# A change to a kernel

A Trainium2 kernel in Tile. Each change is traced through the code before it is run; then its result is given, and at the end why.

## The inputs

From the reference program:

~~~python
D_MODEL = 2048
BATCH = 1
SEQ = 256
DEPTH = 2
GRID_W = 64
CTX_LEN = 256
D_MIX = D_MODEL
SGU_WIDTH = D_MIX // 2
SGU_GROUPS = 8
SGU_GROUP_DIM = SGU_WIDTH // SGU_GROUPS
CHUNK = 128
ATTN_WIDTH = D_MIX - SGU_WIDTH
HEAD_DIM = 128
N_Q_HEADS = ATTN_WIDTH // HEAD_DIM
N_KV_HEADS = 2
KV_WIDTH = N_KV_HEADS * HEAD_DIM
Q_BLOCK = 128
ROPE_THETA = 10000.0
EPS = 1e-6
SPLIT_POINTS = (
    SGU_WIDTH,
    2 * SGU_WIDTH,
    3 * SGU_WIDTH,
    3 * SGU_WIDTH + ATTN_WIDTH,
    3 * SGU_WIDTH + ATTN_WIDTH + KV_WIDTH,
    3 * SGU_WIDTH + ATTN_WIDTH + 2 * KV_WIDTH,
)
KV_START = SPLIT_POINTS[3]
KV_END = SPLIT_POINTS[5]
D_IN = SPLIT_POINTS[5] + ATTN_WIDTH
DEPTH_2 = 4
N_MIXERS = 4
N_SSD = (DEPTH_2 + 3) // 4
N_FOX = (DEPTH_2 + 2) // 4
N_MLA = (DEPTH_2 + 1) // 4
N_S5 = DEPTH_2 // 4
ALPHA = (2.0 * DEPTH_2) ** 0.25
BETA = (8.0 * DEPTH_2) ** -0.25
LN_EPS = 1e-5
RMS_EPS = 1e-6
SSD_EXPAND = 2
SSD_D_INNER = SSD_EXPAND * D_MODEL
SSD_HEADDIM = 64
SSD_GROUPS = 8
def setup_inputs(seed=0):
    out = dict(first_inputs(seed))
    for name, value in second_inputs(seed + 1).items():
        if name != "x":
            out[name + "_2"] = value
    return out
def setup_inputs(seed=0):
    import zlib
    import numpy as np
    out = dict(_drawn_inputs(seed))
    spreads = {}
    factors = {'ctx': 5.32,
     'norm_w': 8.0,
     'b_mod': 6.511,
     'b_sgu': 8.0,
     'v_norm_w': 8.0,
     'q_norm_w': 8.0,
     'k_norm_w': 8.0,
     'ssd_conv_b_2': 200.0,
     'ssd_d_2': 200.0,
     'ssd_norm_w_2': 64.0,
     'mla_q_norm_2': 8.0,
     'mla_kv_norm_2': 8.0,
     's5_lambda_re_2': 64.0,
     's5_lambda_im_2': 64.0,
     's5_log_step_2': 64.0,
     's5_b_re_2': 64.0,
     's5_b_im_2': 64.0,
     's5_c_re_2': 64.0,
     's5_c_im_2': 64.0,
     's5_d_2': 8.0,
     's5_w_glu_2': 3.788,
     's5_b_glu_2': 64.0,
     'ssd_a_log_2': 2.813}
    for name, (base, spread) in spreads.items():
        noise = np.random.default_rng([zlib.crc32(name.encode()), seed]).standard_normal(out[name].shape)
        drawn = base * np.exp(spread * noise) if base else spread * noise
        out[name] = jnp.asarray(drawn.astype(out[name].dtype))
    for name, factor in factors.items():
        out[name] = (out[name] * factor).astype(out[name].dtype)
    return out
~~~

## The kernel

This version passes the check below. Parts that the changes do not touch are left out, as marked.

~~~python
import math
from collections import deque
from contextlib import ExitStack
import numpy as np
import concourse.bass as bass
import concourse.bacc as bacc
import concourse.tile as tile
from concourse import mybir
from concourse.bass_utils import run_bass_kernel_spmd
F32 = mybir.dt.float32
F32R = mybir.dt.float32r
I32 = mybir.dt.int32
# ... lines 13 to 16 left out
P = 128
# ... lines 18 to 39 left out
def _constants():
    pk = _Pack()
    f = np.float32
    pk.add("ident", np.eye(P, dtype=f))
# ... lines 44 to 88 left out
def _layout(a):
# ... lines 90 to 99 left out
        pt = lambda o, n: [w[:, o + i:o + i + cw] for i in range(0, n, cw)]
# ... lines 101 to 130 left out
    q, k, v, z, ff = np.split(a["fox_w_in_2"][0], [D, 2 * D, 3 * D, 4 * D], axis=1)
    sl = lambda m, g: m[:, g * 512:g * 512 + 512]
    out["fox_in"] = _slabs(np.concatenate([sl(m, g) for g in range(4) for m in (v, q, k, z)], axis=1), 4, 512)
    out["fox_f"] = _slabs(np.concatenate([ff, np.zeros((D, 16), ff.dtype)], axis=1), 16, 32)
    out["fox_out"] = _slabs(a["fox_w_out_2"][0], 4, 512)
    w = a["mla_w_in_2"][0]
    out["mla_lat"] = _slabs(w[:, 0:1024], 4, 512)
    out["mla_pe"] = _slabs(np.concatenate([w[:, 1024:1088]] * 2, axis=1), 16, 128)
    out["mla_z"] = _slabs(w[:, 1088:], 4, 512)
    qu = a["mla_w_q_up_2"][0].reshape(512, 16, 192)
    qn, qp = qu[:, :, 0:128].reshape(512, D), qu[:, :, 128:].reshape(512, 1024)
    ku = a["mla_w_kv_up_2"][0].reshape(512, 16, 256)
    kn, kv = ku[:, :, 0:128].reshape(512, D), ku[:, :, 128:].reshape(512, D)
    cols = []
    for g in range(4):
        if g % 2 == 0:
            cols.append(sl(qp, g // 2))
        cols += [sl(qn, g), sl(kn, g), sl(kv, g)]
    out["mla_up"] = _slabs(np.concatenate(cols, axis=1), 4, 512)
    out["mla_out"] = _slabs(a["mla_w_out_2"][0], 4, 512)
    out["pos"] = a["positions_2"].reshape(1, 256)
    st = lambda v: np.ascontiguousarray(v.reshape(64, P).T)
    bl = lambda v: np.ascontiguousarray(v.reshape(64, P, 16).transpose(1, 0, 2)).reshape(P, 1024)
    dsk = np.zeros((P, 64), np.float32)
    dsk[:, 0:16] = a["s5_d_2"][0].reshape(16, P).T
    out["s5_sm"] = np.stack([st(a["s5_lambda_re_2"][0]), st(a["s5_lambda_im_2"][0]), st(np.repeat(a["s5_log_step_2"][0], 64)), dsk], axis=1)
    out["s5_b"] = np.stack([bl(a["s5_b_re_2"][0]), bl(a["s5_b_im_2"][0])])
    ct = lambda v: bl(v.transpose(0, 2, 1))
    out["s5_c"] = np.stack([ct(a["s5_c_re_2"][0]), ct(a["s5_c_im_2"][0])])
    out["s5_in"] = _slabs(a["s5_w_in_2"][0], 4, 512)
    out["s5_glu"] = _slabs(a["s5_w_glu_2"][0], 4, 512)
# ... lines 162 to 168 stand in the diff
NG = 19
class _Task:
    seq = 0
    def __init__(self, gen, n, early=False):
        self.gen, self.n, self.done, self.early = gen, n, False, early
        _Task.seq += 1
        self.seq = _Task.seq
class _Acc:
    def __init__(self, tiles, n, w):
        self.b, self.n, self.w, self.per = tiles, n, w, n // len(tiles)
    def at(self, j):
        return self.b[j // self.per][:, j % self.per, :]
class _Slab:
    def __init__(self, key, kt, cw, spill):
        self.key, self.kt, self.cw, self.spill = key, kt, cw, spill
    def get(self, kk, c0=0, c1=None):
        c1 = self.cw if c1 is None else c1
        per = self.kt // len(self.hs)
        return self.hs[kk // per][:, kk % per, c0:c1], self.ls[kk // per][:, kk % per, c0:c1]
def _par(gens, width):
    gens = list(gens)
    act = []
    i = 0
    while gens or act:
        while gens and len(act) < width:
            act.append(gens.pop(0))
        i %= len(act)
        try:
            next(act[i])
            i += 1
        except StopIteration:
            act.pop(i)
            continue
        yield
class _K:
    def __init__(self, tc, io, L, es, phases):
# ... lines 205 to 209 left out
        self.kp = pool("k", NWK)
# ... lines 211 to 213 left out
        self.pp = pool("pp", 4, space=PSUM)
        self.pm = pool("pm", 4, space=PSUM)
# ... lines 216 to 222 left out
        self.ident = self.c("ident")
        self.last = None
        self.plan, self.pos, self.rawq, self.ready, self.live = [], 0, deque(), deque(), 0
# ... lines 226 to 236 left out
    def S(self, shape, dt=F32, name="S"):
        return self.sp.tile([P] + list(shape), dt, name=name, tag="S", bufs=NSLOT)
    def Wk(self, shape, dt=F32, name="wk"):
        return self.kp.tile([P] + list(shape), dt, name=name, tag="wk")
    def once(self, name):
        return self.cp.tile([P, 512], F32, name=name, tag="once")
    def W4(self, shape, name):
        return self.wp.tile([P] + list(shape), F32, name=name, tag="wmp", bufs=NWM)
    def sm(self, w, name="sm", dt=F32):
        return self.mp.tile([P, w], dt, name=name, tag=f"sm{w}")
    def ps(self, shape, name="ps"):
        return self.pm.tile([P] + list(shape), F32, name=name, tag="pm")
# ... lines 249 to 264 left out
    def bank(self, n, w):
# ... lines 266 to 271 left out
        ps = _Acc([self.pp.tile([P, 512 // w, w], F32, name="pj", tag="pp") for _ in range(n * w // 512)], n, w)
# ... lines 273 to 347 left out
    def pump(self):
        nc = self.nc
        while True:
            while len(self.rawq) < NRAW and self.pos < len(self.plan):
# ... lines 352 to 354 left out
                e.raw = self.wp.tile([P, kt, cw], F32, name="raw", tag="raw", bufs=NRAW)
# ... lines 356 to 360 left out
            if not e.spill and self.live >= NWH:
# ... lines 362 to 364 left out
            if e.spill:
                hk = kt // 2
                e.hs = [self.S([hk, cw], F32R, name="wh") for _ in range(2)]
                e.ls = [self.S([hk, cw], F32R, name="wl") for _ in range(2)]
                for h in range(2):
                    r = e.raw[:, h * hk:h * hk + hk, :]
                    nc.scalar.activation(e.hs[h], r, AF.Copy)
                    nc.vector.tensor_tensor(e.ls[h], r, e.hs[h], op=ALU.subtract)
            else:
                self.live += 1
                e.hs = [self.wp.tile([P, kt, cw], F32R, name="wh", tag="wh", bufs=NWH)]
                e.ls = [self.wp.tile([P, kt, cw], F32R, name="wl", tag="wl", bufs=NWH)]
                nc.scalar.activation(e.hs[0], e.raw, AF.Copy)
                nc.vector.tensor_tensor(e.ls[0], e.raw, e.hs[0], op=ALU.subtract)
# ... lines 379 to 391 left out
    def mm3(self, out, a, b, start, stop):
        (ah, al), (bh, bl) = a, b
        mm = self.nc.tensor.matmul
        mm(out, ah, bh, start=start, stop=False, skip_group_check=True)
        mm(out, ah, bl, start=False, stop=False, skip_group_check=True)
        self.last = mm(out, al, bh, start=False, stop=stop, skip_group_check=True)
    def unit_T(self, src, i0, ns, X, T=256, kt=4, cw=512):
        ps = self.bank(cw // P, T)
        per_bank = 512 // T
        self.begin(ns * kt)
        for s in range(ns):
            e = self.take(src, i0 + s)
            for kk in range(kt):
                k = s * kt + kk
                x = X(k)
                for m in range(cw // P):
                    self.mm3(ps.at(m), e.get(kk, m * P, m * P + P), x, k == 0 and m % per_bank == 0, k == ns * kt - 1)
                self.tick()
                if kk == 0:
# ... lines 411 to 413 left out
    def nat_k(self, ps, e, kk, k, x, t, first, last, per_bank):
        self.mm3(ps.at(t), x, e.get(kk), first and t % per_bank == 0, last)
    def unit_N(self, src, i0, ns, X, nt=2, kt=4, cw=512, tmaj=False, after=None):
        ps = self.bank(nt, cw)
        per_bank = 512 // cw
        nk = ns * kt
        self.begin(nk)
        w = cw / 1024.0
        lead = ns - 4 if tmaj else ns
        for s in range(lead):
            e = self.take(src, i0 + s)
            for kk in range(kt):
                k = s * kt + kk
                for t in range(nt):
                    self.nat_k(ps, e, kk, k, X(k, t), t, k == 0, k == nk - 1, per_bank)
                self.tick(w * nt)
                if kk == 0:
                    self.pump()
            self.drop(e)
        if tmaj:
            es = []
            for t in range(nt):
                for s in range(4):
                    if t == 0:
                        es.append(self.take(src, i0 + lead + s))
                    for kk in range(kt):
                        k = (lead + s) * kt + kk
                        self.nat_k(ps, es[s], kk, k, X(k, t), t, k == 0, k == nk - 1, per_bank)
                        self.tick(w)
                        if kk == 0:
                            self.pump()
                    if t == nt - 1:
# ... lines 446 to 449 left out
    def narrow(self, src, X, cw):
        e = self.take(src, 0)
        ps = self.ps([512], "psn")
        self.begin(4)
        for k in range(16):
            self.mm3(ps[0:cw, 0:256], e.get(k), X(k), k == 0, k == 15)
# ... lines 456 to 460 left out
    def split(self, f, shape, name):
        h = self.S(shape, F32R, name=name + "h")
        l = self.S(shape, F32R, name=name + "l")
        self.nc.scalar.activation(h, f, AF.Copy)
        self.nc.vector.tensor_tensor(l, f, h, op=ALU.subtract)
# ... lines 466 to 516 left out
    def wrap(self, ang, shape):
# ... lines 518 to 520 left out
        V.tensor_scalar(n, n, 12582912.0, None, op0=ALU.subtract)
# ... lines 522 to 537 left out
    def rope(self, z, h0, cos, sin):
        nc = self.nc
        b = min(2, z.shape[1] - h0)
        pr = self.ps([b, 256], "psrot")
        for h in range(b):
            nc.tensor.matmul(pr[:, h, :], self.c("rotT"), z[:, h0 + h, 0:256], start=(h == 0), stop=(h == b - 1), skip_group_check=True)
        zz = z[:, h0:h0 + b, 0:256]
        t = self.Wk([b, 256], name="rt")
        nc.vector.tensor_tensor(t, pr, sin.unsqueeze(1).to_broadcast([P, b, 256]), op=ALU.mult)
        nc.vector.tensor_tensor(zz, zz, cos.unsqueeze(1).to_broadcast([P, b, 256]), op=ALU.mult)
        nc.vector.tensor_tensor(zz, zz, t, op=ALU.add)
    def softmax_rows(self, S, n, out):
        nc = self.nc
        nm = self.sm(1, "nm")
        nc.vector.reduce_max(nm, S, axis=AX.X, negate=True)
        sums = self.sm(1, "sums")
        nc.scalar.activation(out, S, AF.Exp, bias=nm, accum_out=sums)
        ri = self.sm(1, "ri")
        nc.vector.reciprocal(ri, sums)
        nc.vector.tensor_scalar(out, out, ri, None, op0=ALU.mult)
# ... lines 558 to 575 left out
    def new_H(self):
        H = [(self.S([4, 256], F32R, name="Hh"), self.S([4, 256], F32R, name="Hl")) for _ in range(4)]
        return H
    def X_of(self, H, tasks):
        def X(k, t=None):
            for tt in ((0, 1) if t is None else (t,)):
                self.until(tasks[tt][k // 4])
            c = slice(0, 256) if t is None else slice(t * P, t * P + P)
            return H[k // 4][0][:, k % 4, c], H[k // 4][1][:, k % 4, c]
        return X
    def to_T(self, src, h, l, t):
        nc = self.nc
        pt = self.ps([4, P], "psT")
        for m in range(4):
            nc.tensor.transpose(pt[:, m, :], src[:, m * P:m * P + P], self.ident)
        tt = slice(t * P, t * P + P)
        nc.scalar.activation(h[:, :, tt], pt, AF.Copy)
        nc.vector.tensor_tensor(l[:, :, tt], pt, h[:, :, tt], op=ALU.subtract)
# ... lines 594 to 606 left out
    def mod_mm(self, ps, raw, k, start, stop):
        for g in range(4):
            self.nc.tensor.matmul(ps[g * 32:g * 32 + 32, 0:256], self.sil[:, k, :], raw[:, g * 256:g * 256 + 256],
                                  start=start, stop=stop, skip_group_check=True, tile_position=(0, g * 32))
    def mod_end(self, l, q, m):
# ... lines 612 to 617 left out
        pt = self.ps([2, P], "psmt")
        for h in range(2):
            nc.tensor.transpose(pt[:, h, :], m[:, h * P:h * P + P], self.ident)
        v = pt.rearrange("p h (g r) -> p g h r", r=32)
        sh, sc = self.modc[l]
        k0 = q * 4
        nc.vector.tensor_copy(sh[:, k0:k0 + 4, :].rearrange("p (g h) r -> p g h r", h=2), v[:, 0:2, :, 0:2])
# ... lines 625 to 627 left out
        nc.vector.tensor_tensor(sc[:, k0:k0 + 4, :], t.rearrange("p (k r) -> p k r", r=2),
                                self.p(f"norm_w{l}", k0, 4).unsqueeze(2).to_broadcast([P, 4, 2]), op=ALU.mult)
# ... lines 630 to 632 left out
        ps = self.ps([512], "psmod")
# ... lines 634 to 696 left out
    def norm1_tasks(self, l, n, xs, acc, H):
        nc = self.nc
        st = {}
        def gen(q, t):
            if q == 0:
                st[t] = self.rstd_of(acc, n, t)
                yield
            if t == 0:
                H.append((self.S([4, 256], F32R, name="Hh"), self.S([4, 256], F32R, name="Hl")))
            hat = self.Wk([512], name="hat")
            nc.vector.tensor_scalar(hat, xs[q][:, t, :], st[t], None, op0=ALU.mult)
            yield
            pt = self.ps([4, P], "psT")
            for m in range(4):
                nc.tensor.transpose(pt[:, m, :], hat[:, m * P:m * P + P], self.ident)
            f = self.Wk([4, P], name="hf")
            for m in range(4):
                self.affine(f[:, m, :], pt[:, m, :], l, q * 4 + m, n, "act" if q % 2 else "dve")
            tt = slice(t * P, t * P + P)
            h, lo = H[q]
            nc.scalar.activation(h[:, :, tt], f, AF.Copy)
            nc.vector.tensor_tensor(lo[:, :, tt], f, h[:, :, tt], op=ALU.subtract)
            yield
        tasks = [[], []]
        for q in range(4):
            for t in range(2):
                tasks[t].append(self.push(gen(q, t), 3 if q == 0 else 2))
        return tasks
    def kv_task(self, l, parts, pss, kT, kS, v, t0):
        nc = self.nc
        nt = len(parts)
        kr = self.S([nt, 256], name="kr")
# ... lines 729 to 735 stand in the diff
                self.freed(ps)
        def gen():
            kr8 = kr.rearrange("p t (h d) -> p (t h) d", d=P)
            ss = self.sm(8, "kss")
            for i in range(0, 2 * nt, 4):
                sq = self.Wk([4, P], name="ksq")
                nc.scalar.activation(sq, kr8[:, i:i + 4, :], AF.Square)
                nc.vector.tensor_reduce(ss[:, i:i + 4], sq, axis=AX.X, op=ALU.add)
            yield
            rs = self.rsqrt(ss[:, 0:2 * nt], 2 * nt, 1.0 / P, EPS)
            yield
            nc.vector.tensor_tensor(kr8, kr8, rs.unsqueeze(2).to_broadcast([P, 2 * nt, P]), op=ALU.mult)
            yield
            for h in range(2):
                pt = self.ps([4, P], "psT")
                for t in range(nt):
                    nc.tensor.transpose(pt[:, t, :], kr[:, t, h * P:h * P + P], self.ident)
                nc.vector.tensor_scalar(kT[:, h, t0 * P:(t0 + nt) * P], pt[:, 0:nt, :], self.p(f"kn{l}", 0), None, op0=ALU.mult)
                yield
            if t0 == 0:
                self.rope(kT, 0, self.c("cos"), self.c("sin"))
                yield
            if nt == 4 or t0 == 0:
                kS.extend(self.split(kT, [2, 512], "kS"))
# ... lines 760 to 793 stand in the diff
        q = self.S([nt, hpu * P], name="qn")
        q8 = q.rearrange("p t (h d) -> p (t h) d", d=P)
        def evac():
            for i in range(2):
                nc.scalar.activation(q8[:, i * 4:i * 4 + 4, :], ps.b[i].rearrange("p t (h d) -> p (t h) d", d=P), AF.Copy)
                yield
            self.freed(ps)
        def gen():
            ss = self.sm(8, "qss")
            for i in (0, 4):
                sq = self.Wk([4, P], name="qsq")
                nc.scalar.activation(sq, q8[:, i:i + 4, :], AF.Square)
                nc.vector.tensor_reduce(ss[:, i:i + 4], sq, axis=AX.X, op=ALU.add)
            yield
            rs = self.rsqrt(ss, 8, 1.0 / P, EPS, mul=P ** -0.5)
            yield
            nc.vector.tensor_tensor(q8, q8, rs.unsqueeze(2).to_broadcast([P, 8, P]), op=ALU.mult)
            yield
            qT = self.S([hpu, T], name="qT")
            hb = 4 // nt
            for h0 in range(0, hpu, hb):
                pt = self.ps([4, P], "psT")
                for h in range(hb):
                    for t in range(nt):
                        nc.tensor.transpose(pt[:, h * nt + t, :], q[:, t, (h0 + h) * P:(h0 + h) * P + P], self.ident)
                nc.vector.tensor_scalar(qT[:, h0:h0 + hb, :], pt.rearrange("p (h t) c -> p h (t c)", t=nt), self.p(f"qn{l}", 0), None, op0=ALU.mult)
                yield
            for h0 in range(0, hpu, 2):
                self.rope(qT, h0, self.c("cos"), self.c("sin"))
                yield
            qS = self.split(qT, [hpu, T], "qS")
# ... lines 825 to 834 stand in the diff
        return self.push(gen(), 32)
    def sgu_v(self, l, ps, mb, nt, g0, Yd):
        nc = self.nc
        wsT, bsb = self.sgu_consts(l, g0, mb)
        vg = self.S([nt, mb * P], name="vg")
        vg8 = vg.rearrange("p t (g d) -> p (t g) d", d=P)
        def evac():
            for i in range(2):
                nc.scalar.activation(vg8[:, i * 4:i * 4 + 4, :], ps.b[i].rearrange("p t (g d) -> p (t g) d", d=P), AF.Gelu_apprx_tanh)
                yield
            self.freed(ps)
        def gen():
            ss = self.sm(8, "vss")
            for i in (0, 4):
                sq = self.Wk([4, P], name="vsq")
                nc.scalar.activation(sq, vg8[:, i:i + 4, :], AF.Square)
                nc.vector.tensor_reduce(ss[:, i:i + 4], sq, axis=AX.X, op=ALU.add)
                yield
            rs = self.rsqrt(ss, 8, 1.0 / P, EPS)
            yield
            nc.vector.tensor_tensor(vg8, vg8, rs.unsqueeze(2).to_broadcast([P, 8, P]), op=ALU.mult)
            yield
            for m in range(mb):
                pg = self.ps([nt, P], "pssgu")
                for t in range(nt):
                    nc.tensor.matmul(pg[:, t, :], vg[:, t, m * P:m * P + P], wsT[:, m, :], start=(t == 0), stop=(t == nt - 1),
                                     skip_group_check=True)
                nc.vector.scalar_tensor_tensor(Yd[:, m, :].rearrange("p (t q) -> p t q", q=P), pg, self.p(f"vn{l}", g0 + m),
                                               bsb[:, m, :].unsqueeze(1).to_broadcast([P, nt, P]), op0=ALU.mult, op1=ALU.add)
                yield
        self.early(evac())
        return self.push(gen(), 4 + mb)
    def act_mul(self, ps, fn, Yd):
        nc = self.nc
        m, T, b = ps.n, ps.w, ps.per
        g = [self.Wk([b, T], name="gz") for _ in range(m // b)]
# ... lines 871 to 875 left out
        def gen():
            for i in range(m // b):
                y = Yd[:, i * b:i * b + b, :]
# ... lines 879 to 882 left out
    def silu_task(self, ps, sz):
        m, T, b = ps.n, ps.w, ps.per
        def gen():
            for m0 in range(0, m, b):
                self.nc.scalar.activation(sz[:, m0:m0 + b, :], ps.b[m0 // b], AF.Silu)
# ... lines 888 to 890 left out
    def sgu_consts(self, l, g0, mb):
        wsT = self.Wk([mb, P], name="wsT")
        c = slice(g0 * P, (g0 + mb) * P)
# ... lines 894 to 908 left out
    def layer0(self):
        nc = self.nc
        T = 512
# ... lines 912 to 921 left out
        H = [None] * 8
        def hgen(j):
# ... lines 924 to 930 left out
            for kk in range(2):
                k = j * 2 + kk
                pt = self.ps([4, P], "psT")
                for n in range(2):
                    for t in range(2):
                        nc.tensor.transpose(pt[:, n * 2 + t, :], src[n][j // 2][:, t, (k % 4) * P:(k % 4) * P + P], self.ident)
                for n in range(2):
                    self.affine(f[:, kk, n * 256:n * 256 + 256], pt[:, n * 2:n * 2 + 2, :], 0, k, n, "act" if kk else "dve")
# ... lines 939 to 951 left out
        def X(k, t=None):
            ensure(k // 2)
            c = slice(0, 512) if t is None else slice(t * P, t * P + P)
            return H[k // 2][0][:, k % 2, c], H[k // 2][1][:, k % 2, c]
        pk, pv = self.bank(4, 256), self.bank(4, 256)
        pz = _Acc([self.ps([1, T], "pz") for _ in range(2)], 2, T)
        es = {}
        self.begin(48)
        self.bg_every = 0.75
        ensure(1)
        for _ in range(4):
            self.bgstep()
        for q in range(4):
            for u, ps in enumerate((pk, pv, pz)):
                if q % 2 == 0:
                    es[u] = self.take("win0", 2 * u + q // 2)
                for kk in range(q % 2 * 4, q % 2 * 4 + 4):
                    k = q // 2 * 8 + kk
                    if u < 2:
                        for t in range(4):
                            self.nat_k(ps, es[u], kk, k, X(k, t), t, k == 0, k == 15, 2)
                    else:
                        for m in range(2):
                            self.mm3(ps.at(m), es[u].get(kk, m * P, m * P + P), X(k), k == 0, k == 15)
                    self.tick()
                    feed()
                    if kk == 0:
                        self.pump()
                if q % 2 == 1:
                    self.drop(es[u])
                    self.pump()
        for q in (4, 5):
            gate_t = self.bgpush(self.mod_slow(0, q))
        if 1 in self.phases:
# ... lines 986 to 992 stand in the diff
        self.bg_every = 3.0
        for b in range(4):
            if b > 0:
                pz = self.unit_T("win0", u, 2, X, T, 8, 256)
            sz = self.S([2, T], name="sz")
            self.silu_task(pz, sz)
            self.look = 2.0
            pq = self.unit_N("win0", u + 2, 2, X, 4, 8, 256)
            u += 4
            Yd = self.S([2, T], name="Y")
            ysp.append(self.dp.tile([P, 2 * T], F32, name=f"ysp{b}"))
            self.q_task(0, pq, 2, b, T, kS, v, Yd, sz, ysp[b])
            self.look = 16.0
        YS, yt = [None] * 8, []
        def attn(b):
            y = self.S([2, T], name="Y")
            def gen():
                self.load(y, ysp[b].rearrange("p (h t) -> p h t", t=T))
                yield
            self.push(gen(), 1)
            yt.append(self.split_task(y, [2, T], YS, b))
        for b in range(4):
            if b == 3:
                attn(0)
            pv_ = self.unit_N("win0", u, 2, X, 4, 8, 256)
            Yd = self.S([2, T], name="Y")
            self.sgu_v(0, pv_, 2, 4, b * 2, Yd)
            pu = self.unit_T("win0", u + 2, 2, X, T, 8, 256)
            self.act_mul(pu, AF.Gelu_apprx_tanh, Yd)
            pz = self.unit_T("win0", u + 4, 2, X, T, 8, 256)
            self.act_mul(pz, AF.Silu, Yd)
            u += 6
            Y.append(Yd)
# ... lines 1026 to 1029 left out
        yt += [self.split_task(y, [2, T], YS, 4 + j) for j, y in enumerate(Y)]
        def YX(k, t=None):
            self.until(yt[k // 2])
            c = slice(t * P, t * P + P)
# ... lines 1034 to 1037 left out
        def evac(b, n, ps):
# ... lines 1039 to 1044 left out
            c = slice((b % 2) * 256, (b % 2) * 256 + 256)
# ... lines 1046 to 1064 left out
        for b in range(7):
            ps = self.unit_N("wout0", b * 2, 2, YX, 4, 8, 256)
            for n in range(2):
                self.early(evac(b, n, ps))
        ps = self.bank(4, 256)
        es = []
        XC = None
        for n in (1, 0):
            self.begin(8)
            for s in range(2):
                if n == 1:
                    es.append(self.take("wout0", 14 + s))
                for kk in range(8):
                    k = s * 8 + kk
                    for t in (2 * n, 2 * n + 1):
                        self.nat_k(ps, es[s], kk, k, YX(k, t), t, k == 0, k == 15, 2)
                    self.tick(0.5)
                    if kk == 0:
                        self.pump()
                if n == 0:
                    self.drop(es[s])
            self.early(evac(7, n, ps))
            if n == 1 and 1 in self.phases:
                XC = self.layer1_norm(1, outs[1], acc1)
        if "oc" in self.io:
            self.flush()
            self.store("oc", outs[1])
        return outs[0], acc1, XC
    def layer1_norm(self, n, xs, acc):
        if hasattr(self, "mod1_t"):
            self.bguntil(self.mod1_t)
        H = []
# ... lines 1097 to 1103 stand in the diff
        self.kv_task(1, [(pc.at(t)[:, 0:256], pc.at(t)[:, 256:512]) for t in range(2)], (pc,), kT, kS, v, 2)
        YS, yt = [None] * 4, [None] * 4
        self.bg_every = 4.0
        def sgu(b, u):
            pv_ = self.unit_N("win1", u, 4, XX)
            Yd = self.S([4, 256], name="Y")
            self.sgu_v(1, pv_, 4, 2, b * 4, Yd)
            pu = self.unit_T("win1", u + 4, 4, XX)
            self.act_mul(pu, AF.Gelu_apprx_tanh, Yd)
            pz = self.unit_T("win1", u + 8, 4, XX)
            self.act_mul(pz, AF.Silu, Yd)
            yt[2 + b] = self.split_task(Yd, [4, 256], YS, 2 + b)
        sgu(0, 0)
        self.start_pre()
        px = self.unit_N("win1", 12, 4, XX)
        self.kv_task(1, [(px.at(t)[:, 0:256], px.at(t)[:, 256:512]) for t in range(2)], (px,), kT, kS, v, 0)
        self.look = 12.0
        for b in range(2):
            pz = self.unit_T("win1", 16 + b * 8, 4, XX)
            sz = self.S([4, 256], name="sz")
            self.silu_task(pz, sz)
            pq = self.unit_N("win1", 20 + b * 8, 4, XX)
            Yd = self.S([4, 256], name="Y")
            self.q_task(1, pq, 4, b, 256, kS, v, Yd, sz)
            yt[b] = self.split_task(Yd, [4, 256], YS, b)
        sgu(1, 32)
        self.look = 6.0
        YX = self.YX(YS, yt)
        st = {"H": None}
        def evac(q, ps, ts, H):
            g = self.Wk([512], name="gate")
            self.bcast(g, self.gate_d[1][0:1, q * 512:q * 512 + 512])
# ... lines 1136 to 1161 left out
        X = self.X_of(H, tasks)
# ... lines 1163 to 1165 left out
    def YX(self, YS, yt):
        def X(k, t=None):
            self.until(yt[k // 4])
            c = slice(0, 256) if t is None else slice(t * P, t * P + P)
# ... lines 1170 to 1174 left out
    def out_ln(self, i, w, X, xs, ns, last=False):
        nc = self.nc
        V = nc.vector
        st = self.mp.tile([P, 2, 4, 6], F32, name="bnst", tag="bnst", bufs=1)
# ... lines 1179 to 1181 left out
        def evac(q, ps, ts):
            for t in ts:
                V.scalar_tensor_tensor(xs[q][:, t, :], xs[q][:, t, :], ALPHA, ps.at(t), op0=ALU.mult, op1=ALU.add)
                V.bn_stats(st[:, t, q, :], xs[q][:, t, :])
# ... lines 1186 to 1189 left out
        def norm(t, q):
            if q == 0:
                mv = self.sm(2, "mv")
                V.bn_aggr(mv, st[:, t, :, :].rearrange("p q s -> p (q s)"))
# ... lines 1194 to 1197 left out
            V.scalar_tensor_tensor(v, v, mean, gb["ln_g"][q // 2][:, q % 2, :], op0=ALU.subtract, op1=ALU.mult)
# ... lines 1199 to 1238 left out
    def silu_nat(self, ps, sz):
# ... lines 1240 to 1246 left out
        def gen():
            for t in range(2):
                pt = self.ps([4, P], "psT")
                for m in range(4):
                    nc.tensor.transpose(pt[:, m, :], z[:, t, m * P:m * P + P], self.ident)
                nc.vector.tensor_copy(sz[:, :, t * P:t * P + P], pt)
# ... lines 1253 to 1260 left out
    def ssd_dt(self, pd, col, scr):
        nc = self.nc
        V, A, T = nc.vector, nc.scalar, nc.tensor
# ... lines 1264 to 1268 left out
        yield from self.log1pexp(v, 64, l)
# ... lines 1270 to 1278 left out
        pt = self.ps([5, 64], "psc")
        for j, s in enumerate((acs[:, 0:128], acs[:, 128:256], dt[:, 0:128], dt[:, 128:256], dte)):
            T.transpose(pt[:, j, :], s, self.ident[0:64, 0:64])
# ... lines 1282 to 1300 left out
    def ssd_group(self, g, bt, ct, xg, sz, col, scr, Yg):
        nc = self.nc
        V, A, T = nc.vector, nc.scalar, nc.tensor
# ... lines 1304 to 1312 left out
        def mb(h, c):
            M = self.Wk([4, P], name="M")
            for e in range(4):
                V.scalar_tensor_tensor(M[:, e, :], ab[h][:, e, c * P:c * P + P], col[:, c, g * 8 + h * 4 + e:g * 8 + h * 4 + e + 1],
                                       self.c("mask_sl"), op0=ALU.subtract, op1=ALU.min)
# ... lines 1318 to 1323 left out
        T.transpose(pbn[:, 0, :], bt[:, 0:P], self.ident)
        for c in range(2):
            T.matmul(pbn[:, 1 + c, :], bt[:, c * P:c * P + P], ct[:, c * P:c * P + P], start=True, stop=True, skip_group_check=True)
        bn = self.Wk([4, P], name="bn")
        A.activation(bn[:, 0:3, :], pbn[:, 0:3, :], AF.Copy)
# ... lines 1329 to 1345 left out
        for c in range(2):
            pt = self.ps([4, P], "psT")
            for m in range(4):
                T.transpose(pt[:, m, :], xg[:, m, c * P:c * P + P], self.ident)
# ... lines 1350 to 1354 left out
        for h in range(2):
            py = self.ps([2, 256], "psy")
            for c in range(2):
                if (h, c) == (0, 1):
# ... lines 1359 to 1361 left out
                    A.activation(prev, pst, AF.Copy)
                    yield
                M = Ms[(h, c)]
                for e in range(4):
# ... lines 1366 to 1368 left out
                    T.matmul(o, xdt[:, c, hd:hd + 64], M[:, e, :], start=(c == 0 and m == 0), stop=(c == 0),
                             skip_group_check=True, tile_position=(0, hp))
                    if c == 1:
                        T.matmul(o, prev[:, hd:hd + 64], CE[:, e, :], start=False, stop=True,
                                 skip_group_check=True, tile_position=(0, hp))
# ... lines 1374 to 1382 left out
            V.tensor_tensor(Yg[:, 2 * h:2 * h + 2, :], Yg[:, 2 * h:2 * h + 2, :], sz[:, 2 * h:2 * h + 2, :], op=ALU.mult)
# ... lines 1384 to 1393 left out
        for m in range(2):
            for t in range(2):
                T.matmul(pq[:, t:t + 1], sqs[0][:, m, t * P:t * P + P], self.c("ones")[:, 0:1],
                         start=(m == 0 and t == 0), stop=(m == 1), skip_group_check=True)
        rs = self.rsqrt(pq[:, 0:2], 2, 1.0 / 512, EPS)
        dg = self.Wk([2, P], name="dg")
        for t in range(2):
            V.tensor_scalar(dg[:, t, :], self.ident, rs[:, t:t + 1], None, op0=ALU.mult)
        yield
        yield
        pr = self.ps([2, P], "psr")
        for t in range(2):
            T.matmul(pr[:, t, :], self.c("ones"), dg[:, t, :], start=(t == 0), stop=(t == 1), skip_group_check=True)
        for m in range(4):
            V.scalar_tensor_tensor(Yg[:, m, :], Yg[:, m, :], self.p("ssd_nw", g * 4 + m), pr.rearrange("p t q -> p (t q)"),
                                   op0=ALU.mult, op1=ALU.mult)
        yield
    def ssd(self, xs, X):
        nc = self.nc
        Y = []
# ... lines 1414 to 1417 left out
        for g in range(8):
            if g == 7:
                yt = [self.split_task(Y[j], [4, 256], YS, j) for j in range(2)]
            sz = self.S([4, 256], name="sz")
            if g == 0:
                pz = self.unit_N("ssd_in", 0, 4, X, tmaj=True)
                self.silu_nat(pz, sz)
                pd = self.narrow("ssd_dt", X, 64)
                self.push(self.ssd_dt(pd, col, scr), 4)
            else:
                pz = self.unit_T("ssd_in", u * 4, 4, X)
                self.silu_task(pz, sz)
# ... lines 1430 to 1442 left out
            self.push(self.ssd_group(g, bc[:, 2 * (g % 2), :], bc[:, 2 * (g % 2) + 1, :], xg, sz, col, scr, Yg), NG)
# ... lines 1444 to 1446 left out
    def causal_head(self, mk, v, m, Yd, sz):
        nc = self.nc
        L = mk()
        for a, n in ((0, P), (P, 2 * P)):
            self.softmax_rows(L[:, a:a + n], n, L[:, a:a + n])
        yield
        pt = self.ps([3, P], "psT")
        for j in range(3):
            nc.tensor.transpose(pt[:, j, :], L[:, j * P:j * P + P], self.ident)
        PT = self.Wk([3, P], name="PT")
        nc.scalar.activation(PT, pt, AF.Copy)
        yield
        po = self.ps([512], "pso")
        nc.tensor.matmul(po[:, 0:256], v[:, 0, m * P:m * P + P], PT[:, 0:2, :], start=True, stop=False, skip_group_check=True)
        nc.tensor.matmul(po[:, P:256], v[:, 1, m * P:m * P + P], PT[:, 2, :], start=False, stop=True, skip_group_check=True)
        nc.vector.tensor_tensor(Yd, po[:, 0:256], sz, op=ALU.mult)
        yield
    def evac_task(self, ps, dst, eng, scale=None):
        nc = self.nc
        n = ps.per
        def gen():
            for i in range(2):
                s, d = ps.b[i], dst[:, i * n:i * n + n, :]
                if eng == "act":
                    nc.scalar.activation(d, s, AF.Copy, scale=1.0 if scale is None else scale)
# ... lines 1472 to 1481 left out
    def fox_f(self, pf, cq, scr):
        nc = self.nc
        V, A, T = nc.vector, nc.scalar, nc.tensor
# ... lines 1485 to 1488 left out
        yield from self.log1pexp(f, 16, l)
        V.scalar_tensor_tensor(l, f, 0.0, l, op0=ALU.min, op1=ALU.subtract)
        self.cumsum(cum[0:16, 0, :], l, 16)
        A.activation(cum[0:16, 1, :], cum[0:16, 0, :], AF.Copy, scale=-1.0)
        nc.sync.dma_start(out=scr.rearrange("o (h t) -> (o h) t", t=256), in_=cum[0:16, 1, :])
        yield
        pt = self.ps([2, 16], "psc")
        for t in range(2):
            T.transpose(pt[:, t, :], cum[0:16, 0, t * P:t * P + P], self.ident[0:16, 0:16])
        V.tensor_copy(cq, pt)
        yield
    def fox(self, xs, X):
        nc = self.nc
        V, A, T = nc.vector, nc.scalar, nc.tensor
# ... lines 1503 to 1506 left out
        def heads(g, q, k, v, sz, Yg):
# ... lines 1508 to 1514 left out
            def mk(m):
                h = g * 4 + m
                def f():
                    s = self.ps([512], "pss")
                    T.matmul(s[:, 0:P], q[:, m, 0:P], k[:, m, 0:P], start=True, stop=False, skip_group_check=True)
                    T.matmul(s[:, P:384], q[:, m, P:256], k[:, m, :], start=False, stop=True, skip_group_check=True)
# ... lines 1521 to 1525 left out
            yield from _par([self.causal_head(mk(m), v, m, Yg[:, m, :], sz[:, m, :]) for m in range(4)], 3)
            YS.append(self.split(Yg, [4, 256], "Ys"))
            yield
        for g in range(4):
            u = g * 16
            pv = self.unit_N("fox_in", u, 4, X, tmaj=(g == 0))
            v = self.S([2, 512], name="v")
            self.evac_task(pv, v, "act")
# ... lines 1534 to 1543 left out
            sz = self.S([4, 256], name="sz")
            self.silu_task(pz, sz)
            Yg = self.S([4, 256], name="Yg")
            yt.append(self.push(heads(g, q, k, v, sz, Yg), 20))
# ... lines 1548 to 1559 left out
    def latent(self, ps, w):
        nc = self.nc
        out = []
        raw = self.S([2, 512], name="latr")
        def evac():
            for t in range(2):
                nc.scalar.activation(raw[:, t, :], ps.at(t), AF.Copy)
                yield
            self.freed(ps)
        def gen():
# ... lines 1570 to 1577 left out
            for t in range(2):
# ... lines 1579 to 1581 left out
                pt = self.ps([4, P], "psT")
                for m in range(4):
                    nc.tensor.transpose(pt[:, m, :], x[:, m * P:m * P + P], self.ident)
# ... lines 1585 to 1590 left out
        def X(k, t=None):
            self.until(tk)
            c = slice(0, 256) if t is None else slice(t * P, t * P + P)
            return out[0][0][:, k, c], out[0][1][:, k, c]
        return X
    def mla(self, xs, X):
        nc = self.nc
        V, A, T = nc.vector, nc.scalar, nc.tensor
# ... lines 1599 to 1601 left out
        def tables():
# ... lines 1603 to 1608 left out
            yield from self.sincos(ang, [256], sin, cos)
# ... lines 1610 to 1613 left out
        def kp_():
            A.activation(kpe[:, 0, :], pe, AF.Copy)
# ... lines 1616 to 1621 left out
        def heads(g, q, k, v, qp, sz, Yg):
            def mk(m):
# ... lines 1624 to 1626 left out
                def f():
                    s = self.ps([512], "pss")
                    T.matmul(s[:, 0:P], q[:, m, 0:P], k[:, m, 0:P], start=True, stop=False, skip_group_check=True)
                    T.matmul(s[:, 0:P], a[:, 0:P], b[:, 0:P], start=False, stop=False, skip_group_check=True)
                    T.matmul(s[:, P:384], q[:, m, P:256], k[:, m, :], start=False, stop=False, skip_group_check=True)
                    T.matmul(s[:, P:384], a[:, P:256], b, start=False, stop=True, skip_group_check=True)
# ... lines 1633 to 1636 left out
            yield from _par([self.causal_head(mk(m), v, m, Yg[:, m, :], sz[:, m, :]) for m in range(4)], 3)
# ... lines 1638 to 1644 left out
        for g in range(4):
            pz = self.unit_T("mla_z", g * 4, 4, X)
            sz = self.S([4, 256], name="sz")
            self.silu_task(pz, sz)
# ... lines 1649 to 1659 left out
            yt.append(self.push(heads(g, q, k, v, qp, sz, Yg), 18))
        self.look = 6.0
        return self.out_ln(2, "mla_out", self.YX(YS, yt), xs, 4)
    def s5_pre(self):
        nc = self.nc
        V, A, T, G = nc.vector, nc.scalar, nc.tensor, nc.gpsimd
        self.s5rho = self.cp.tile([P, 64], F32, name="s5rho")
        self.s5k = [self.dp.tile([P, 224], F32, name=f"s5k{b}") for b in range(16)]
        self.s5t = [[self.dp.tile([P, 1024], F32, name=f"s5t{b}_{i}") for i in range(6)] for b in range(8)]
# ... lines 1669 to 1675 left out
        sub = lambda o, x, y: V.tensor_tensor(o, x, y, op=ALU.subtract)
# ... lines 1677 to 1738 left out
        for b in range(8):
# ... lines 1740 to 1743 left out
            yield from self.sincos(ang, [8, 64], o[:, 1, :, :], o[:, 0, :, :])
            nc.sync.dma_start(out=self.s5t[b][5].rearrange("p (a b c) -> p a b c", a=2, b=8), in_=o)
            yield
        halves = [(slice(h * 64, h * 64 + 64), slice(h * 16, h * 16 + 16)) for h in range(2)]
        N = 4
        for b in range(16):
            blk = slice(b * N, b * N + N)
            bw = lambda v: v[:, blk].unsqueeze(2).to_broadcast([P, N, 16])
            raw = self.Wk([4, N, 16], name="s5raw")
            for i, nm in enumerate(("s5_b", "s5_c")):
# ... lines 1754 to 1766 left out
            for k in range(4):
                s = 3 - k
                if k == 0:
                    for hp, hc in halves:
                        A.activation(g1t[hp, 0, :, s, hc], Br[hp], AF.Copy)
                        A.activation(g1t[hp, 1, :, s, hc], Bi[hp], AF.Copy)
# ... lines 1773 to 1783 left out
            for im in range(2):
                pt = self.ps([4, P], "psT")
                for i in range(N):
                    T.transpose(pt[:, i, :], g1t[:, im, i, :, :].rearrange("p s c -> p (s c)"), self.ident)
                o = self.Wk([512], name="g1")
                A.activation(o, pt.rearrange("p a b -> p (a b)"), AF.Copy)
                nc.sync.dma_start(out=dst(im), in_=o)
                yield
            cl = [self.W4([N, 8, 32], "cl")[:, :, 0:5, :] for _ in range(2)]
            for t in cl:
                G.memset(t, 0.0)
            for k in range(5):
                if k == 0:
                    for hp, hc in halves:
                        A.activation(cl[0][hp, :, 0, hc], cr[hp], AF.Copy)
                        A.activation(cl[1][hp, :, 0, hc], ci[hp], AF.Copy, scale=-1.0)
                else:
# ... lines 1801 to 1805 left out
                    for hp, hc in halves:
                        sub(cl[0][hp, :, k, hc], u1[hp], u2[hp])
                        V.scalar_tensor_tensor(cl[1][hp, :, k, hc], u3[hp], -1.0, u4[hp], op0=ALU.mult, op1=ALU.subtract)
# ... lines 1809 to 1812 left out
            for i in range(N):
                for im in range(2):
                    T.matmul(pk[i * 32:i * 32 + 32, 0:P], g1t[:, im, i, 3, :], cl[im][:, i, 0:4, :].rearrange("p s c -> p (s c)"),
                             start=(im == 0), stop=(im == 1), skip_group_check=True, tile_position=(0, i * 32))
# ... lines 1817 to 1820 left out
            A.activation(o[:, 4:7, :], pkv[:, 1:4, :], AF.Copy)
# ... lines 1822 to 1830 left out
    def s5_stack(self, pu, us):
        nc = self.nc
        usv = us.rearrange("p (m q) c -> p q m c", q=4)
        for s in range(4):
            for q in range(4):
                for i in range(2):
                    o, i_ = usv[s * 32:s * 32 + 32, q, 2 * i:2 * i + 2], pu.b[i][q * 32:q * 32 + 32, :, s:256:4]
                    if i:
                        nc.scalar.activation(o, i_, AF.Copy)
# ... lines 1840 to 1844 left out
    def s5_blocks(self, b, us, Yv):
        nc = self.nc
        V, A, T = nc.vector, nc.scalar, nc.tensor
# ... lines 1848 to 1865 left out
        for i_ in (0, 1):
            pe = self.ps([8, 64], "pse")
            g = m3(G[i_])
            for i in range(8):
                T.matmul(pe[:, i, :], g[:, i, :], ub(i), start=(i == 0), stop=(i == 7), skip_group_check=True)
# ... lines 1871 to 1873 left out
        for (x, y, op) in ((E[0], E[1], ALU.add), (E[1], E[0], ALU.subtract)):
# ... lines 1875 to 1892 left out
        for im, (x, y, op) in enumerate(((zr, zi, ALU.subtract), (zi, zr, ALU.add))):
# ... lines 1894 to 1899 left out
        py = self.ps([8, 64], "psy5")
        for j, (gi, rhs) in enumerate(((4, None), (2, 0), (3, 1))):
            g = m3(G[gi])
            for i in range(8):
                T.matmul(py[:, i, :], g[:, i, :], ub(i) if rhs is None else Sp[:, rhs, i, :],
                         start=(j == 0 and i == 0), stop=(j == 2), skip_group_check=True)
# ... lines 1906 to 1912 left out
    def s5(self, xs, X):
        nc = self.nc
        V, A = nc.vector, nc.scalar
        SZ = [self.S([4, 256], name="sz")]
# ... lines 1917 to 1919 left out
        for j in range(4):
# ... lines 1921 to 1925 left out
            def both(j=j, us=us, Yv=Yv):
                yield from _par([self.s5_blocks(j * 2 + i, us, Yv) for i in range(2)], 1)
            self.push(both(), 30)
            Y.append(Yj)
        for j in range(1, 4):
            pz = self.unit_T("s5_in", 16 + j * 4, 4, X)
            sz = self.S([4, 256], name="sz")
            self.silu_task(pz, sz)
            SZ.append(sz)
        self.look = 6.0
        YS = [None] * 4
        yt = [self.split_task(y, [4, 256], YS, j) for j, y in enumerate(Y)]
# ... lines 1938 to 1974 left out
    def run(self):
# ... lines 1976 to 1979 left out
        X = None
# ... lines 1981 to 1984 left out
        elif 1 in ph:
# ... lines 1986 to 1989 left out
            for n, s in enumerate((xs, cs)):
# ... lines 1991 to 1995 left out
        else:
            xs = [self.load_quarter("x", q) for q in range(4)]
            X = self.start_X(xs)
# ... lines 1999 to 2032 left out
~~~

## The check

Each version is built for the chip and then run in the instruction-level simulator with its race detector on. The run must end, and the outputs must be finite and agree with the reference within bounds. A version can fail by a data race, a semaphore race, a deadlock, NaN or inf, wrong values, a read of memory that it has not written, or a refusal by the build. The simulator fills memory that was never written with NaN and refuses most reads of bytes that still belong to an earlier tile. Tile gives a tile its slot at its first write; tiles of one tag take their slots in the order in which the code first writes them, while other ready work may be reordered; a deadlock over slots is found when the kernel is built. The race detector takes semaphore waits and drains, with what follows from them, as order. Queue order serves between TensorE's matmuls and transposes, except in the row-tile case below; on another engine it does not order a compute instruction's write after an earlier compute instruction's read, whatever the distance. It also counts as data races, when nothing orders them, two engines on one PSUM bank and 32-partition quadrant, reads included; two matmuls from different row tiles of one tiling mode into one bank and quadrant; and two Pool instructions in which different Q7 cores both read or both write the same 16 partitions, the cores being counted from each operand's start partition. A wait on an engine's compute instruction covers its earlier compute instructions. Most reads of SBUF or PSUM bytes last written under another tensor's name are refused, padding included.

## Change 1, to the kernel above

~~~diff
--- before.py
+++ after.py
@@ -162,7 +162,7 @@
     out["s5_out"] = _slabs(a["s5_w_out_2"][0], 4, 512)
     out["ln_g"], out["ln_b"] = a["ln_g_2"], a["ln_b_2"]
     return {k: np.ascontiguousarray(v) for k, v in out.items()}, L
-NSLOT, NRAW, NWH, NWK, NWM = 24, 2, 3, 8, 4
+NSLOT, NRAW, NWH, NWK, NWM = 24, 2, 3, 9, 4
 AHEAD = 3
 AH0 = 6
 SPL = 6
@@ -729,7 +729,8 @@
         def evac():
             for i, (pk, pv) in enumerate(parts):
                 nc.scalar.activation(kr[:, i, :], pk, AF.Copy)
-                nc.vector.tensor_copy(v[:, t0 + i, :], pv)
+                nc.scalar.activation(v[0][:, t0 + i, :], pv, AF.Copy)
+                nc.vector.tensor_tensor(v[1][:, t0 + i, :], pv, v[0][:, t0 + i, :], op=ALU.subtract)
                 if i % 2 == 1:
                     yield
             for ps in pss:
@@ -760,34 +761,37 @@
                 yield
         self.early(evac())
         return self.push(gen(), 6)
-    def attn1_head(self, qS, j, kS, v, g, nt, st):
-        nc = self.nc
-        def one(tt):
-            k0 = 0 if tt < 2 else 2
+    def attn1_head(self, qS, j, kS, v, g, nt, Yd, sz):
+        nc = self.nc
+        def pair(t0):
+            k0 = 0 if t0 < 2 else 2
             nk = 4 - k0
-            s = self.ps([512], "pss")
-            self.mm3(s[:, 0:nk * P], [x[:, j, tt * P:tt * P + P] for x in qS], [x[:, g, k0 * P:512] for x in kS], True, True)
-            pr = self.Wk([4, P], name="prob")
-            prf = pr.rearrange("p a b -> p (a b)")[:, 0:nk * P]
-            self.softmax_rows(s[:, 0:nk * P], nk * P, prf)
-            yield
-            pt = self.ps([4, P], "psT")
-            for kk in range(nk):
-                nc.tensor.transpose(pt[:, kk, :], pr[:, kk, :], self.ident)
-            PT = self.Wk([4, P], name="PT")
-            nc.scalar.activation(PT[:, 0:nk, :], pt[:, 0:nk, :], AF.Copy)
-            yield
-            if "po" not in st:
-                st["po"], st["n"] = self.ps([4, P], "pso"), 0
-            po = st["po"]
-            for kk in range(nk):
-                nc.tensor.matmul(po[:, tt, :], v[:, k0 + kk, g * P:g * P + P], PT[:, kk, :],
-                                 start=(st["n"] == 0 and kk == 0), stop=(kk == nk - 1), skip_group_check=True)
-            st["n"] += 1
-            if st["n"] == nt:
-                st["end"](po[:, 0:nt, :])
-            yield
-        return [one(t) for t in range(nt)]
+            prs = []
+            for tt in (t0, t0 + 1):
+                s = self.ps([512], "pss")
+                self.mm3(s[:, 0:nk * P], [x[:, j, tt * P:tt * P + P] for x in qS], [x[:, g, k0 * P:512] for x in kS], True, True)
+                pr = self.Wk([4, P], name="prob")
+                prf = pr.rearrange("p a b -> p (a b)")[:, 0:nk * P]
+                self.softmax_rows(s[:, 0:nk * P], nk * P, prf)
+                prs.append(pr)
+                yield
+            po = self.ps([256], "pso")
+            for k in range(0, nk, 2):
+                pt = self.ps([2, 2, P], "psT")
+                for kk in range(2):
+                    for i, pr in enumerate(prs):
+                        nc.tensor.transpose(pt[:, kk, i, :], pr[:, k + kk, :], self.ident)
+                PT = [self.Wk([2, 256], F32R, name="PT") for _ in range(2)]
+                pt = pt.rearrange("p k t c -> p k (t c)")
+                nc.scalar.activation(PT[0], pt, AF.Copy)
+                nc.vector.tensor_tensor(PT[1], pt, PT[0], op=ALU.subtract)
+                yield
+                for kk in range(2):
+                    self.mm3(po, [x[:, k0 + k + kk, g * P:g * P + P] for x in v], [x[:, kk, :] for x in PT], k + kk == 0, k + kk == nk - 1)
+            c = slice(t0 * P, t0 * P + 256)
+            nc.vector.tensor_tensor(Yd[:, j, c], po, sz[:, j, c], op=ALU.mult)
+            yield
+        return [pair(t) for t in range(0, nt, 2)]
     def q_task(self, l, ps, hpu, b, T, kS, v, Yd, sz, spill=None):
         nc = self.nc
         nt = T // P
@@ -825,10 +829,8 @@
             yield
             gens = []
             for j in range(hpu):
-                def end(po, j=j):
-                    nc.vector.tensor_tensor(Yd[:, j, :], po.rearrange("p t c -> p (t c)"), sz[:, j, :], op=ALU.mult)
-                gens += self.attn1_head(qS, j, kS, v, (b * hpu + j) // 4, nt, {"end": end})
-            yield from _par(gens, 3)
+                gens += self.attn1_head(qS, j, kS, v, (b * hpu + j) // 4, nt, Yd, sz)
+            yield from _par(gens, 2)
             if spill is not None:
                 nc.sync.dma_start(out=spill, in_=Yd.rearrange("p h t -> p (h t)"))
         self.early(evac())
@@ -986,7 +988,7 @@
             for q in range(6):
                 self.mod1_t = self.bgpush(self.mod_slow(1, q))
         self.bg_every = 4.0
-        kT, kS, v = self.S([2, 512], name="kT"), [], self.S([4, 256], name="v")
+        kT, kS, v = self.S([2, 512], name="kT"), [], [self.S([4, 256], F32R, name="v") for _ in range(2)]
         self.kv_task(0, [(pk.at(t), pv.at(t)) for t in range(4)], (pk, pv), kT, kS, v, 0)
         Y, ysp, u = [], [], 4
         self.look = 16.0
@@ -1097,7 +1099,7 @@
         return self.X_of(H, self.norm1_tasks(1, n, xs, acc, H))
     def layer1(self, xs, acc, XC):
         nc = self.nc
-        kT, kS, v = self.S([2, 512], name="kT"), [], self.S([4, 256], name="v")
+        kT, kS, v = self.S([2, 512], name="kT"), [], [self.S([4, 256], F32R, name="v") for _ in range(2)]
         self.reload(xs)
         XX = self.layer1_norm(0, xs, acc)
         pc = self.unit_N("win1", 12, 4, XC)
~~~

### Trace

1. The hunks, in order.
- Hunk 1: `NWK` goes from 8 to 9, the slot count of tag `wk`.
- Hunk 2: `kv_task.evac` writes V as a high part `v[0]` (ScalarE) and a low part `v[1]` (VectorE), both from PSUM `pv`.
- Hunk 3: `attn1_head` builds one generator per pair of query tiles. It touches tag `pm` (`pss`, `pso` now `[256]`, `psT` now `[2, 2, P]`), tag `wk` (two `prob`, two F32R `PT` per trip), `v`, `Yd`, `sz`.
- Hunk 4: `q_task` drops `end`, passes `Yd, sz`, and runs `_par` at width 2.
- Hunks 5 and 6: `v` becomes two F32R tiles of tag `S` in `layer0` and `layer1`.

2. Writing V. Does every byte of both parts get written? Layer 0 has four parts with `t0 = 0`, filling rows 0..3. Layer 1 calls `kv_task` with `t0 = 2` and then `t0 = 0`, two parts each, before the first `q_task`. The subtract has one PSUM tensor input, `pv`, and one SBUF input; the Trainium skill, PSUM — Partial Sum Buffer, allows one PSUM input on VectorE. In layer 1 `pk` and `pv` of one `t` share a bank (`pc.at(t)[:, 0:256]` and `[:, 256:512]`), so ScalarE and VectorE both read it. Tile serializes same-bank accesses of two engines within one tile, and the subtract also waits for `v[0]`. Rows 0..3 are covered.

3. Indices in `pair`. For `t0 = 0`: `k0 = 0`, `nk = 4`, `k` runs 0, 2. For `t0 = 2` (layer 0 only, `nt = 4`): `k0 = 2`, `nk = 2`, `k` runs 0. `pt[:, kk, i, :]` receives the transpose of key block `k + kk` for query tile `i`: four 128-column blocks, 2048 bytes, one bank, all written. After the rearrange, `PT[.][:, kk, :]` is 128 keys by 256 queries. The stationary operand is V row `k0 + k + kk`, which runs 0..3 or 2..3, columns `g * P` onward. The output `po` is 128 head dims by 256 queries, matching `Yd[:, j, c]` with `c` = 0:256 or 256:512. The shapes agree.

4. Accumulation. `start` holds at `k + kk == 0` only, on the first matmul of `mm3`. The transposes of trip `k = 2` go to `pt`, a separate live tile and so another bank; they cannot clear the bits of `po`. One group per bank.

5. Tag `wk`. Each pair holds two `prob` until its last transposes and two `PT` per trip until its `mm3` calls. Two pairs with `nk = 4`: four `prob`, plus two `PT` each, is 8. At trip `k = 2` a pair's `prob` readers are the transposes, issued before its new `PT` writes, and its earlier `PT` readers are issued before those. The count stays within 9, leaving one slot for other tasks. The extra slot is 2 KiB per partition; the pool lines are left out, so no total can be formed.

6. Tag `pm`, four slots: `self.pm = pool("pm", 4, space=PSUM)`. Round-robin of pairs A and B with `nk = 4`, listing first writes: sA0, sB0, sA1, sB1, ptA0, ptB0, then poA with ptA1, then poB with ptB1. Each `s` is released after its Exp, each `pt` after the copy and subtract that follow in the same step. `po = self.ps([256], "pso")` takes its slot at the first `mm3`, after the first `yield` of the loop. On the last trip the `mm3` calls and the final multiply are in one step, so `po` crosses a `yield` only between trips `k = 0` and `k = 2`. The peak of tiles whose release lies in a later step is poA and poB; the `pt` tiles cycle through the other two slots.

7. Does anything else hold `pm` across these steps? In `layer0`, `pz = _Acc([self.ps([1, T], "pz") for _ in range(2)], 2, T)` holds two slots until `silu_task(pz, sz)` for `b = 0`, which is called before `q_task`. Background tasks are also live: `self.bgpush(self.mod_slow(0, q))` and `mod_slow(1, q)`, with `ps = self.ps([512], "psmod")`. How long `psmod` lives across yields is in left-out lines. One such tile gives poA, poB, psmod and one slot for `pt`, which still cycles. A deadlock needs two foreign long-lived tiles, which the printed lines do not show.

8. Tag `S`, `NSLOT = 24`, unchanged. The change adds one long-lived tile per layer. Layer 0 attention, `b = 0`: `H` has 8 entries of two parts, 16 tiles if they come from `S` (lines left out). Add `v` 2, `kS` 2, `sz` 1, `qS` 2, `Yd` 1: 24. Before that: at the `kS` split, H 16, `v` 2, `kT` 1, `kS` 2, possibly `sz`: 22. In `q_task`: 20 standing, `sz`, `q`, `qT`: 23. `q` is last read by the transposes that feed `qT`; the split then has 20, `sz`, `qT`, `qS` 2: 24. `qT` is released by the subtract, and `Yd` takes its slot at the first final multiply: 24.

9. Can a 25th write be traced before a release? `silu_task(pz, sz)` for `b = 1` and the early `evac` writing `q` for `b = 1` each take a slot. If either is traced while task `b = 0` holds `sz`, `qS` and `Yd`, the count passes 24. The `evac` goes through `self.early`, and `self.look` is 2.0 during the q unit and 16.0 otherwise, which suggests that pending tasks are drained before it; `push`, `early`, `tick` and `begin` are left out. The residual tiles `src` may also use `S`; those lines are left out too. With a single `v` the same walk gives 23, which leaves one spare slot under 24; the change uses it up on this count but does not exceed it.

10. Later phases. In the SGU loop of layer 0 `v` and `kS` are released once the last `q_task` ends. Until then: H 16, `v` 2, `kS` 2, `sz`, `qS` 2, `Yd`: 24, and `vg` of `sgu_v` is written by an early `evac` after the next unit. The same pacing question as step 9 applies. Layer 1 has H of 8 tiles per normalised stream, and `XC` is read only by the `pc` unit; what `xs` holds is left out.

11. The removed `end`. It carried one multiply per head; each pair now multiplies its own 256 columns, and all pairs finish inside `yield from _par(gens, 2)` before the spill DMA reads `Yd`. Both halves are written in layer 0, the single 0:256 range in layer 1. The engines write F32R into SBUF only, and `mm3` gets F32R on both sides.

12. Weighing. Indices, accumulation flags, PSUM operands and write coverage close on printed lines. The remaining risk is a slot cycle at build: tag `S` reaches 24 of 24 on the count of step 8, and `pm` has two slots pinned by `po`. No printed line forces either over its limit. The riskiest new access is the accumulation into `po` across a `yield`, closed by `k + kk == 0` as the only start and by `pt` living in its own bank. The forecast is a pass, with a slot deadlock as the main alternative.

Verdict before the run: it passes the check (chance of passing: 62 in 100).

### Result

The version passed the check.

## Why change 1 passed

A near version deadlocked:

~~~text
DeadlockException: Deadlock detected!
Tile PT_1881 (needed by I-1888, InstTensorTensor from kernel.py::785) is waiting for a slot of tag 'S' of pool 's' (bufs=24); all of that tag's slots are held by Hh_1012, Hh_1187, Hh_1230, Hh_352, Hh_371, Hh_670, Hh_725, Hh_957, Hl_1013, Hl_1188, Hl_1231, Hl_353, Hl_372, Hl_671, Hl_726, Hl_958, PT_1880, kSh_1672, kSl_1673, qSh_1785, qSl_1786, sz_1352, v_1349, v_1350.
Tile pso_1969 (needed by I-1970, InstMatmult from kernel.py::395) is waiting for a slot of tag 'pm' of pool 'pm' (bufs=4); all of that tag's slots are held by psT_1882, psT_1904, psT_1915, psT_1922.
[cut]
~~~

From that version to this one:

~~~diff
--- before.py
+++ after.py
@@ -163,5 +163,5 @@
     out["ln_g"], out["ln_b"] = a["ln_g_2"], a["ln_b_2"]
     return {k: np.ascontiguousarray(v) for k, v in out.items()}, L
-NSLOT, NRAW, NWH, NWK, NWM = 24, 2, 3, 8, 4
+NSLOT, NRAW, NWH, NWK, NWM = 24, 2, 3, 9, 4
 AHEAD = 3
 AH0 = 6
@@ -776,16 +776,17 @@
                 prs.append(pr)
                 yield
-            PT = [self.S([4, 256], F32R, name="PT") for _ in range(2)]
-            for i, pr in enumerate(prs):
-                pt = self.ps([4, P], "psT")
-                for kk in range(nk):
-                    nc.tensor.transpose(pt[:, kk, :], pr[:, kk, :], self.ident)
-                h, lo = (x[:, 0:nk, i * P:i * P + P] for x in PT)
-                nc.scalar.activation(h, pt[:, 0:nk, :], AF.Copy)
-                nc.vector.tensor_tensor(lo, pt[:, 0:nk, :], h, op=ALU.subtract)
-                yield
             po = self.ps([256], "pso")
-            for kk in range(nk):
-                self.mm3(po, [x[:, k0 + kk, g * P:g * P + P] for x in v], [x[:, kk, :] for x in PT], kk == 0, kk == nk - 1)
+            for k in range(0, nk, 2):
+                pt = self.ps([2, 2, P], "psT")
+                for kk in range(2):
+                    for i, pr in enumerate(prs):
+                        nc.tensor.transpose(pt[:, kk, i, :], pr[:, k + kk, :], self.ident)
+                PT = [self.Wk([2, 256], F32R, name="PT") for _ in range(2)]
+                pt = pt.rearrange("p k t c -> p k (t c)")
+                nc.scalar.activation(PT[0], pt, AF.Copy)
+                nc.vector.tensor_tensor(PT[1], pt, PT[0], op=ALU.subtract)
+                yield
+                for kk in range(2):
+                    self.mm3(po, [x[:, k0 + k + kk, g * P:g * P + P] for x in v], [x[:, kk, :] for x in PT], k + kk == 0, k + kk == nk - 1)
             c = slice(t0 * P, t0 * P + 256)
             nc.vector.tensor_tensor(Yd[:, j, c], po, sz[:, j, c], op=ALU.mult)
~~~

The change could most easily have broken on tag `S`. Making `v` a pair brings the tiles standing there during layer 0 attention to 23: 8 `Hh`, 8 `Hl`, 2 `v`, 2 `kS`, 2 `qS`, `sz`. With `NSLOT = 24`, one slot remains, and `Yd` needs it at the final multiply.

The deciding rule comes from the message: a tile waits while all of its tag's slots are held, and the build deadlocks when the release depends on that wait. The near version has `PT = [self.S([4, 256], F32R, name="PT") for _ in range(2)]`. `PT_1880` took the 24th slot. `PT_1881`, written by the subtract I-1888, needed a 25th. `PT_1880` is freed only after the `mm3` calls, which also read `PT_1881`, and the `qS`, `kS`, `v` and `sz` holders await attention. The `pm` wait is likely a consequence: each `psT` stays held until its blocked subtract has read it.

The line that keeps this version right is `PT = [self.Wk([2, 256], F32R, name="PT") for _ in range(2)]`. It moves both parts to tag `wk`, where two pairs use 4 `prob` and 4 `PT`, 8 of 9 slots. Whether `NWK = 8` would suffice is not run. Before the change `v` was one tile and `PT` was already in `wk`. The chip is not run.

The trace in hindsight. Step 8 decided it: its count of 24 on tag `S` matches the holders in the message, with `PT_1880` standing where the trace put `Yd`. Step 5 placed `PT` in `wk` at 8 of 9 slots, but the trace never named that as what spares `S`.

Step 8 guessed that `H` comes from `S`; the message lists 16 `Hh`/`Hl` tiles there. Steps 5, 7, 9 and 10 rested on left-out lines. The pass settles those doubts for this build: the SBUF total fits, and neither `S` nor `pm` closes a cycle. Step 12 named a slot cycle, with tag `S` at 24 of 24, as the remaining risk, and the near version bears that out; it called the `po` accumulation only the riskiest new access.

To carry over. When a change splits a long-lived tile into high and low parts or adds scratch tiles to a shared tag, list the tag's holders by name at the busiest point and compare with `bufs`. Both tiles of a high and low pair must fit at once when the second is computed from the first, since the first is not freed until the second has been written.
